# A change to a kernel

A Trainium2 kernel in Tile. Each change is traced through the code before it is run; then its result is given, and at the end why.

## The inputs

From the reference program:

~~~python
D_MODEL = 1024
BATCH = 1
SEQ = 512
DEPTH = 2
GLA_HEADS = 4
GLA_DK = 64
GLA_DV = 128
GLA_GATE_RANK = 16
GLA_GATE_TEMP = 16.0
GLA_CHUNK = 64
NSA_HEADS = 8
NSA_KV_GROUPS = 2
NSA_HPG = NSA_HEADS // NSA_KV_GROUPS
NSA_DH = 64
NSA_CMP_BLOCK = 32
NSA_CMP_STRIDE = 16
NSA_CMP_HIDDEN = 128
NSA_SEL_BLOCK = 64
NSA_TOPN = 16
NSA_WINDOW = 512
NSA_QBLOCK = 128
NSA_BRANCHES = 3
SGU_WIDTH = 2 * D_MODEL
SGU_GROUPS = 8
SGU_CHUNK = 128
FFN_HIDDEN = 4 * D_MODEL
NORM_EPS = 1e-6
NEG_BIG = -1e30
POS_BIG = 1e30
EVEN_PROJ_SIZES = (GLA_HEADS * GLA_DK, GLA_HEADS * GLA_DK, GLA_HEADS * GLA_DV, GLA_GATE_RANK, GLA_HEADS * GLA_DV, NSA_HEADS * NSA_DH, NSA_KV_GROUPS * NSA_DH, NSA_KV_GROUPS * NSA_DH, NSA_KV_GROUPS * NSA_DH, NSA_KV_GROUPS * NSA_DH, NSA_KV_GROUPS * NSA_DH, NSA_KV_GROUPS * NSA_DH, NSA_HEADS * NSA_BRANCHES)
EVEN_PROJ_WIDTH = sum(EVEN_PROJ_SIZES)
EVEN_MIX_WIDTH = GLA_HEADS * GLA_DV + NSA_HEADS * NSA_DH
DEPTH_2 = 1
HEAD_DIM = 64
N_HEADS_B = 4
def setup_inputs(seed=0):
    out = dict(first_inputs(seed))
    for name, value in second_inputs(seed + 1).items():
        if name != "x":
            out[name + "_2"] = value
    return out
def setup_inputs(seed=0):
    import zlib
    import numpy as np
    out = dict(_drawn_inputs(seed))
    spreads = {}
    factors = {'nsa_gate_b': 4.701,
     'o_ln_g': 3.8,
     'o_ln_b': 8.0,
     'b_ada_2': 6.216,
     'norm_mix_2': 8.0,
     'norm_ffn_2': 8.0,
     'norm_final_2': 2.781}
    for name, (base, spread) in spreads.items():
        noise = np.random.default_rng([zlib.crc32(name.encode()), seed]).standard_normal(out[name].shape)
        drawn = base * np.exp(spread * noise) if base else spread * noise
        out[name] = jnp.asarray(drawn.astype(out[name].dtype))
    for name, factor in factors.items():
        out[name] = (out[name] * factor).astype(out[name].dtype)
    return out
~~~

## The kernel

This version passes the check below. Parts that the changes do not touch are left out, as marked.

~~~python
from contextlib import ExitStack, nullcontext
import numpy as np
import concourse.bacc as _bacc
import concourse.bass as bass
import concourse.tile as tile
from concourse import mybir
from concourse.bass_utils import run_bass_kernel_spmd
F32 = mybir.dt.float32
F32R = mybir.dt.float32r
BF = mybir.dt.bfloat16
U32 = mybir.dt.uint32
AF = mybir.ActivationFunctionType
ALU = mybir.AluOpType
AX = mybir.AxisListType
PSUM = bass.MemoryType.PSUM
P = 128
T = 512
NT = 4
# ... lines 19 to 22 left out
E_GQ, E_GK, E_GV, E_GLR, E_GR, E_NQ = 0, 256, 512, 1024, 1040, 1552
E_KC, E_VC, E_KS, E_VS, E_KW, E_VW, E_NG = 2064, 2192, 2320, 2448, 2576, 2704, 2832
# ... lines 25 to 30 left out
def plan():
    u = []
    def fm(tag, name, layer, cols, k0=0, kc=KD):
        u.append((tag, name, layer, k0, kc, np.asarray(cols)))
# ... lines 35 to 44 left out
    tm = np.concatenate([_r(E_VS), _r(E_VW), _r(E_NG, 24), _r(E_GLR, 16)])
    for k0, kc in ((0, 3), (3, 3), (6, 2)):
# ... lines 47 to 137 left out
WMAX = 1024
HALVES = ((0, 256), (256, 512))
def build_consts():
    i = np.arange(P)
    q, k = i[:, None], i[None, :]
    parts = {}
# ... lines 144 to 159 left out
    for name, a in parts.items():
        a = np.asarray(a, np.float32).reshape(P, -1)
        off[name] = (n, a.shape[1])
        cols.append(a)
# ... lines 164 to 170 left out
VEC_SIZES.update(ln_g=16, ln_b=16, nmix=8, nffn=8, nfin=8, b_ada=48, bf=4,
                 gn=4, ngb=24, posk=16, posv=16, w2k=128, w2v=64)
VEC_OFF = {}
_n = 0
for _k, _v in VEC_SIZES.items():
# ... lines 176 to 182 stand in the diff
    def norm(a0, b0, a1, b1, d0, e0, c1, d1, e1):
        return (((a0, 0), (b0, 0), (99, 0)), ((a1, 1), (b1, 1), (d0, 0), (e0, 0), (c1, 1)), ((d1, 1), (e1, 1)))
    k0, k1 = (tuple((k, i) for k in range(KD)) for i in range(2))
# ... lines 186 to 194 left out
class Kernel:
# ... lines 196 to 199 left out
        self.pbufs = {}
# ... lines 201 to 206 left out
    def unit(self, tag):
        nc = self.nc
        t, _, _, _, kc, cols = self.plan[self.pos]
# ... lines 210 to 212 left out
        raw, hi, lo = (self.turned(r).tile([P, WMAX], dt, tag="w", name=f"w{r}{self.pos}")
# ... lines 214 to 222 left out
    def split(self, hi, lo, src):
        self.nc.scalar.copy(hi, src)
        self.nc.vector.tensor_tensor(lo, src, hi.bitcast(F32), ALU.subtract)
    def mm3(self, out, s, m, start, stop):
        mm = self.nc.tensor.matmul
        mm(out, s[0], m[0], start=start, stop=False)
        mm(out, s[0], m[1], start=False, stop=False)
        self.gemm = mm(out, s[1], m[0], start=False, stop=stop).ins
    def bank(self, ps, name, tag=None):
        if tag is None:
            self.turn = (self.turn + 1) % 2
            tag = "go"[self.turn] if self.wide else "g"
        return ps.tile([P, T], F32, tag=tag, name=f"{name}{self.pos}", bufs=self.pbufs[tag])
    def fm_unit(self, w, x, ps):
        kc, n = w[0].shape[1], w[0].shape[2]
# ... lines 238 to 243 left out
    def fm(self, tag, x):
        return next(self.fm_unit(self.unit(tag), x, self.ps))
    def head(self, tag, x, tm=False, more=()):
        ps = self.ps
        ws, extra = [], []
        outs = [self.bank(ps, f"h{j}_", "go"[j % 2]) for j in range(4)]
        outs += [self.bank(ps, f"h{j}_", "s") for j in range(4, 4 + len(more))]
        def step(i):
            t0, t1 = HALVES[i]
            n = KD if more else KD - 2 * i
            order = [(k, j) for k in range(n) for j in range(4)]
            order += [(k, j) for j in range(4) for k in range(n, KD)]
            for k, j in order:
                while len(ws) < 4:
                    ws.append(self.unit(tag))
                w = [ws[k // 2][e][:, k % 2] for e in range(2)]
                if not tm:
                    self.mm3(outs[j][:, t0:t1], tuple(w[e][:, j * P:(j + 1) * P] for e in range(2)),
                             (x[0][:, k, t0:t1], x[1][:, k, t0:t1]), k == 0, k == KD - 1)
                    yield 1
                elif j < 2:
                    c = 2 * i + j
                    self.mm3(outs[c], tuple(x[e][:, k, c * P:(c + 1) * P] for e in range(2)), w, k == 0, k == KD - 1)
                    yield 2
            for j, t in enumerate(more):
                if i == 0:
                    extra.append(self.unit(t))
                for k in range(KD):
                    self.mm3(outs[4 + j][:, t0:t1], tuple(w[:, k] for w in extra[j]), (x[0][:, k, t0:t1], x[1][:, k, t0:t1]),
                             k == 0, k == KD - 1)
                    yield 1
        return outs, step
    def tail(self, parts, evac):
        first = min(p[2] for p in parts)
        def step(i):
# ... lines 279 to 306 left out
        for at, part in sorted(events, key=lambda e: e[0]):
# ... lines 308 to 312 left out
    def tm(self, tag, x, ksplit, n, cls=False, pairs=((0, 1), (2, 3))):
        ws = [self.unit(tag) for _ in ksplit]
        for pair in pairs:
            outs = {i: self.bank(self.ps, f"t{i}_") for i in pair}
            k = 0
            for w, kc in zip(ws, ksplit):
                for kk in range(kc):
                    for i in pair:
                        if cls:
                            s = tuple(x[j][:, k].rearrange("p (l r) -> p r l", r=4)[:, i] for j in range(2))
                        else:
                            s = tuple(x[j][:, k, i * P:(i + 1) * P] for j in range(2))
                        self.mm3(outs[i][:, :n], s, (w[0][:, kk], w[1][:, kk]), k == 0, k == KD - 1)
                    k += 1
            for i in pair:
                yield i, outs[i]
    def stat_add(self, ss, src, j, last=KD - 1):
# ... lines 330 to 336 left out
        if j < last:
            nc.gpsimd.tensor_tensor(ss["acc"], ss["acc"], sq, ALU.add)
            return
        with self.tc.high_priority(URGENT):
            nc.vector.tensor_tensor(ss["acc"], ss["acc"], sq, ALU.add)
    def stat_sum(self, ss):
# ... lines 343 to 351 stand in the diff
        nc = self.nc
        n = out.shape[1]
        t = self.small.tile([P, NT], F32, tag="ph", name="ph", bufs=3)
        nc.vector.tensor_scalar(t[:, :n], src, mul, add, ALU.mult, ALU.add)
        nc.gpsimd.tensor_tensor(out, t[:, :n], self.mhalf[:, :n], ALU.pow)
    def col_to_bc(self, o, cols):
        for i in range(cols.shape[1]):
            self.mark = self.nc.tensor.matmul(o[:, i * P:(i + 1) * P], cols[:, i:i + 1].to_broadcast([P, P]), self.ident,
                                              start=True, stop=True).ins
    def rstd(self, ss):
        col = self.small.tile([P, 2], F32, tag="rcol", name="rcol", bufs=4)
        with self.tc.high_priority(URGENT):
            self.pow_half(col, ss["ps"], 1.0 / D, EPS)
# ... lines 365 to 369 left out
    def vec(self, name, i=None):
        o, n = VEC_OFF[name]
        if i is not None:
            o, n = o + i, 1
        return self.vecs[:, o:o + n] if o < NVEC else self.vecs0[:, o - NVEC:o - NVEC + n]
    def cst(self, name):
        o, n = self.coff[name]
        if o < NCONST:
            return self.consts[:, o:o + n]
        return self.consts0[:, o - NCONST:o - NCONST + n]
    def region(self, pool, dt=F32R):
        return pool.tile([P, KD, T], dt, tag="a", name=f"a{self.pos}")
    def pair(self, pool):
        return self.region(pool), self.region(pool)
# ... lines 384 to 387 left out
    def bridge(self, m, gname, ss, s2, x, nxt, rb, col, i):
# ... lines 389 to 392 left out
        _, b = self.rstd(ss)
# ... lines 394 to 397 left out
                t = self.tmp.tile([P, 256], F32, tag="pn", name="pn")
# ... lines 399 to 412 left out
    def shifted(self, x, b, g, sh, i):
        nc = self.nc
        t0, t1 = HALVES[i]
        for k in range(KD):
            yield
            s = self.mod[:, sh * 8 + k:sh * 8 + k + 1]
            t = self.tmp.tile([P, 256], F32, tag="pn", name="mi")
            nc.vector.scalar_tensor_tensor(t, self.h[:, k, t0:t1], g[:, k:k + 1], b, ALU.mult, ALU.mult)
            nc.scalar.activation(x[0][:, k, t0:t1], t, AF.Identity, bias=s)
            nc.vector.scalar_tensor_tensor(x[1][:, k, t0:t1], t, s, x[0][:, k, t0:t1].bitcast(F32), ALU.add, ALU.subtract)
    def boundary(self, tail, bridge, head, where):
        for _ in tail(0):
            pass
        b = [bridge(i) for i in range(2)]
        for step, events in zip((tail(1), head(0), head(1)), where):
            self.woven(step, [(at, b[i]) for at, i in events])
    def run(self):
        tc, nc, a = self.tc, self.nc, self.a
# ... lines 431 to 439 stand in the diff
            self.tmp = pool("tmp", 2)
            self.rings = {r: [pool("w" + r, n)] * n for r, n in RINGS[0]}
            self.A = pool("A", 2)
# ... lines 443 to 447 left out
            self.ident = self.cst("ident")
            self.ones = cp.tile([P, P], F32, name="ones")
            nc.vector.memset(self.ones, 1.0)
            self.mhalf = cp.tile([P, NT], F32, name="mhalf")
            nc.vector.memset(self.mhalf, -0.5)
            self.identb = cp.tile([P, P], BF, name="identb")
# ... lines 454 to 459 stand in the diff
            self.hp = pool("hp", reuse_waits="tile")
            self.mp = pool("mp", reuse_waits="tile")
            self.B = pool("B", 2, reuse_waits="tile")
            self.h = self.hp.tile([P, KD, T], F32, name="h")
            nc.scalar.dma_start(self.h, a["xT"])
            m = self.region(self.mp, F32)
            ss = self.stats()
            def evac0(j, i, o):
                t0, t1 = HALVES[i]
                nc.scalar.copy(m[:, j, t0:t1], o)
                self.stat_add(ss[i], o, j)
            o = self.fm("eo", cat)
            for i, (t0, t1) in enumerate(HALVES):
                evac0(0, i, o[:, t0:t1])
            tail = self.tail([([self.unit("eo") for _ in range(7)], cat, 1)], evac0)
# ... lines 475 to 477 left out
            tail, ss = self.mixer2(tail, m, post, ss)
            self.swiglu(tail, ss)
            assert self.pos == len(self.plan)
# ... lines 481 to 486 stand in the diff
            x = self.pair(self.A)
            self.consts0 = nb.tile([P, a["consts"].shape[1] - NCONST], F32, name="consts0")
            self.vecs0 = nb.tile([P, a["vecs"].shape[1] - NVEC], F32, name="vecs0")
            qs = nb.tile([P, 2, 4, T], F32R, name="qs")
            khh = [[nb.tile([P, T], F32R, name=f"khh{i}{g}") for g in range(2)] for i in range(2)]
            klo = [[nb.tile([P, T], F32R, name=f"klo{i}{g}") for g in range(2)] for i in range(2)]
            ntm = nb.tile([P, NT, 40], F32, name="ntm")
            vhl = nb.tile([P, NT, 4, P], F32R, name="vhl")
            hid = [nb.tile([P, 2, 32], F32, name=f"hidg{i}") for i in range(2)]
            kc = [nb.tile([P, 64], F32R, name=f"kc{i}") for i in range(2)]
            vcmp = [nb.tile([P, 2, 4, 64], F32R, name=f"vcmp{e}") for e in range(2)]
            zero = nb.tile([P, 32], F32, name="zero")
            nc.gpsimd.memset(zero, 0.0)
# ... lines 500 to 506 stand in the diff
                    if k < 2:
                        first.append(self.unit(("kc", "vc")[k]))
                nc.sync.dma_start(self.consts, a["consts"][:, :NCONST])
# ... lines 510 to 512 left out
                for k in range(KD):
                    self.scaled(x, xin[:, k], k, self.vec("ng00", k), 0, T)
                    for i, (t0, t1) in enumerate(HALVES):
# ... lines 516 to 522 stand in the diff
                for i, (t0, t1) in enumerate(HALVES):
                    self.stat_sum(ss[i])
                    c, b = self.rstd(ss[i])
                    nc.vector.tensor_copy(col[:, 2 * i:2 * i + 2], c)
                    nc.scalar.copy(rb[:, t0:t1], b)
                stk = []
                for i, o in enumerate(outs):
                    t = cb.tile([P, T], F32, name=f"cT{i}")
                    nc.vector.tensor_mul(t, o, rb)
# ... lines 532 to 535 left out
                    stk.append(s)
                def compressed(i):
                    blk = cb.tile([P, 16, 2, 31], F32, name=f"blk{i}")
                    pos = self.vec("posk" if i == 0 else "posv")
                    v = stk[i].rearrange("p g (n s) -> p s g n", s=16)
                    for half in range(2):
                        for g in range(2):
# ... lines 543 to 549 stand in the diff
                    nc.gpsimd.memset(hid[i], 0.0)
                    self.gelu(hid[i][:, :, 0:31], hp[:, :62], cb)
                for i in range(6):
                    if i >= 4:
                        compressed(i - 4)
# ... lines 555 to 557 left out
                    for g in range(2):
                        u, v = (slice(e * 64, e * 64 + 64) for e in (g, 1 - g))
                        t = cb.tile([P, T], F32, tag="qt", name="qt", bufs=3)
                        if i < 4:
                            nc.vector.scalar_tensor_tensor(t[u], o[u], 0.125, rb[u], ALU.mult, ALU.mult)
                        else:
                            nc.vector.tensor_mul(t[u], o[u], rb[u])
                        nc.scalar.dma_start(t[v], t[u])
                        hi = qs[:, g, i] if i < 4 else khh[i - 4][g]
                        nc.scalar.copy(hi, t)
                        if i < 4:
                            nc.vector.tensor_tensor(qs[v, g, i], t[v], hi[v].bitcast(F32), ALU.subtract)
                        else:
                            nc.vector.tensor_tensor(klo[i - 4][g], t, hi.bitcast(F32), ALU.subtract)
                for i, o in self.tm("ntm", x, (3, 3, 2), 296):
                    t = cb.tile([P, 256], F32, tag="qt", name="vt", bufs=3)
                    nc.scalar.activation(t, o[:, :256], AF.Copy, scale=col[:, i:i + 1])
# ... lines 575 to 581 stand in the diff
                    nc.scalar.copy(kc[g][:, :32], o[:, g * 32:g * 32 + 32])
                    u, v = (slice(e * 64, e * 64 + 64) for e in (g, 1 - g))
                    nc.vector.tensor_tensor(kc[g][u, 32:], o[u, g * 32:g * 32 + 32], kc[g][u, :32].bitcast(F32), ALU.subtract)
# ... lines 585 to 591 stand in the diff
                                         start=True, stop=True)
                for i in range(4):
                    r = slice(32 * i, 32 * i + 32)
                    self.split(vcmp[0][r, :, i], vcmp[1][r, :, i], o[r, :128].rearrange("p (g d) -> p g d", g=2))
            wk = ctx.enter_context(tc.tile_pool(name="nwk", bufs=3, reuse_waits="tile"))
# ... lines 597 to 613 stand in the diff
        t = pool.tile([P, 62], F32, tag="ge", name="ge", bufs=2)
        nc.scalar.activation(t, z, AF.Square)
        nc.vector.tensor_scalar(t, t, 0.044715, 1.0, ALU.mult, ALU.add)
        nc.vector.tensor_mul(t, t, z)
        nc.scalar.activation(t, t, AF.Exp, scale=-2.0 * float(np.sqrt(2.0 / np.pi)))
# ... lines 619 to 628 stand in the diff
        gt = nb.tile([P, NT, 24], F32, name="gates")
        nc.vector.tensor_tensor(gt, ntm[:, :, 0:24], self.vec("ngb").unsqueeze(1).to_broadcast([P, NT, 24]), ALU.add)
        nc.scalar.activation(gt, gt, AF.Exp, scale=-1.0)
        nc.vector.tensor_scalar_add(gt, gt, 1.0)
# ... lines 633 to 716 stand in the diff
                    lo = (h % 2) * 64
                    t = ob[lo:lo + 64, h // 2]
# ... lines 719 to 724 stand in the diff
        for kb in range(nk):
            nc.tensor.transpose(pt[:, kb * P:(kb + 1) * P], p[:, kb * P:(kb + 1) * P], self.ident)
        n = nk * P
        if eng % 2 == 0:
            nc.scalar.copy(pts[:, :n], pt[:, :n])
        else:
            nc.vector.tensor_copy(pts[:, :n], pt[:, :n])
        for kb in range(nk):
            nc.tensor.matmul(o, pts[:, kb * P:(kb + 1) * P], v(kb), start=kb == 0, stop=kb == nk - 1)
    def log_sigmoid(self, out, z, wk, n):
        nc = self.nc
        t = wk.tile([P, n], F32, tag="b" if n == T else "a", name="ls1", bufs=2 if n == T else 1)
        u = wk.tile([P, n], F32, tag="b", name="ls2", bufs=2 if n == T else 1)
        nc.vector.tensor_scalar(u, z, 0.0, None, ALU.min)
        nc.vector.scalar_tensor_tensor(t, u, 2.0, z, ALU.mult, ALU.subtract)
        nc.scalar.activation(t, t, AF.Exp)
        nc.scalar.activation(t, t, AF.Ln, bias=self.ones[:, 0:1])
        nc.vector.tensor_tensor(out, u, t, ALU.subtract)
    def gla(self, x, col, rb, ntm, gb, wk):
        nc, a = self.nc, self.a
        gk = gb.tile([P, 2, T], F32, name="gk")
        gq = gb.tile([P, 4, T], F32, name="gq")
        nc.gpsimd.memset(gq, 0.0)
        wg = gb.tile([17, 256], F32, name="wg")
        nc.gpsimd.dma_start(wg, a["wgate"])
        rs = gb.tile([P, NT, T], F32, tag="gv", name="reset")[:, 0]
        nc.gpsimd.memset(rs, 1.0)
        nc.gpsimd.memset(rs.rearrange("p (n s) -> p n s", s=64)[:, :, 0:1], 0.0)
        at = gb.tile([P, NT, P], F32, name="at")
        nc.gpsimd.memset(at, 0.0)
# ... lines 755 to 790 stand in the diff
            t = wk.tile([P, T], F32, tag="b", name="e1")
            nc.vector.tensor_tensor(t.rearrange("p (n s) -> p n s", s=64), last.to_broadcast([P, 8, 64]), b3, ALU.subtract)
            nc.scalar.activation(t, t, AF.Exp, scale=1.0 / 16.0)
            nc.vector.tensor_mul(t, t, gk[:, i])
            o = self.bank(self.ps, "ktp", "g")
            for c in range(NT):
                nc.tensor.transpose(o[:, c * P:(c + 1) * P], t[:, c * P:(c + 1) * P], self.ident)
            nc.vector.tensor_copy(ktok[:, :, i], o.rearrange("p (c d) -> p c d", c=NT))
            t = wk.tile([P, T], F32, tag="b", name="e2")
            nc.scalar.activation(t, b[:, i], AF.Exp, scale=1.0 / 16.0)
            for e in range(2):
                r = slice(e * 64, e * 64 + 64)
                nc.vector.tensor_mul(gq[r, 2 * i + e], gq[r, 2 * i + e], t[r])
# ... lines 804 to 865 stand in the diff
            wk = ctx.enter_context(tc.tile_pool(name=f"fw{l}", bufs=3, reuse_waits="tile"))
            if l == 0:
                self.ada = ctx.enter_context(tc.tile_pool(name="ada", bufs=2, reuse_waits="tile"))
            x = self.pair(self.B)
            rb = self.rb_tile()
            outs, head = self.head("w1", x, more=("w1",) * 2)
            s2 = self.stats(ss)
            self.boundary(tail, lambda i: self.bridge(m, post, ss[i], s2, x, f"ng{l}2", rb, None, i), head, PLACES[f"ffn{l}"])
            m = self.region(self.mp, F32)
            def w1():
                y = self.region(self.A)
# ... lines 877 to 908 left out
        for _ in range(units):
# ... lines 910 to 915 left out
    def modulation(self, step):
# ... lines 917 to 926 left out
        lo, hi = (48 * (step + i - 1) // 7 for i in range(2))
# ... lines 928 to 932 left out
    def sgu(self, tail, m, post, ss):
        tc, nc, a = self.tc, self.nc, self.a
        with ExitStack() as ctx:
            vp = ctx.enter_context(tc.tile_pool(name="vp", bufs=1, reuse_waits="tile"))
            wk = ctx.enter_context(tc.tile_pool(name="gw", bufs=2, reuse_waits="tile"))
            x = self.pair(self.B)
            rb = self.rb_tile()
            col = vp.tile([P, NT], F32, name="colg")
            outs, head = self.head("sv", x, tm=True)
# ... lines 942 to 950 left out
            stats = vp.tile([P, NT, 4, 6], F32, name="bst")
# ... lines 952 to 957 left out
            rs = vp.tile([P, NT], F32, name="rs")
# ... lines 959 to 1013 left out
    def mixer2(self, tail, m, post, ss):
        tc, nc, a = self.tc, self.nc, self.a
        slopes = [2.0 ** (-8.0 * h / 12.0) for h in range(1, 13)]
        with ExitStack() as ctx:
            vp = ctx.enter_context(tc.tile_pool(name="v2", bufs=1, reuse_waits="tile"))
            wk = ctx.enter_context(tc.tile_pool(name="wk2", bufs=2, reuse_waits="tile"))
            st = ctx.enter_context(tc.tile_pool(name="st2", bufs=4, reuse_waits="tile"))
# ... lines 1021 to 1031 left out
            outs, head = self.head("kq", x, more=("ka",) * 2)
# ... lines 1033 to 1048 left out
            def kq(k, q):
                r = self.region(self.A)
                ks, qs = [], []
# ... lines 1052 to 1062 left out
            def scores(s, q, k, lo, i0, n, k0, stop=True):
                r = slice(lo, lo + 64)
                q = tuple(t[r, i0:i0 + P] for t in q)
                k = tuple(t[r, k0:k0 + n] for t in k)
                mm = nc.tensor.matmul
                mm(s, q[0], k[0], start=True, stop=False)
                mm(s, q[0], k[1], start=False, stop=False)
                mm(s, q[1], k[0], start=False, stop=stop)
# ... lines 1071 to 1109 left out
            pairs = {}
# ... lines 1111 to 1118 left out
            SM = [None] + [vp.tile([P, 4, 4], F32, name=f"SM{g}") for g in (1, 2)]
# ... lines 1120 to 1122 left out
            def classes():
                for g in (1, 2):
                    dist = self.cst(f"dist{g}")
                    for hh in range(4):
                        h = 4 * g + hh
                        lo = (h % 2) * 64
# ... lines 1129 to 1138 left out
                        for r in range(4):
                            nc.scalar.activation(p[:, r * P:(r + 1) * P], L[:, r], AF.Exp, bias=MX[g][:, r, hh:hh + 1],
                                                 accum_out=SM[g][:, r, hh:hh + 1])
                        pts = wk.tile([P, T], F32, tag="pts", name="pts12")
# ... lines 1143 to 1151 left out
            def natural():
                dist = self.cst("dist0")
                for i in range(NT):
# ... lines 1155 to 1157 left out
                    ks, qs = pairs["a"]
# ... lines 1159 to 1161 left out
                    for h in range(4):
# ... lines 1163 to 1167 left out
                        nc.scalar.activation(p[:, :n], L[:, :n], AF.Exp, bias=nat[:, i, 256 + h:257 + h],
                                             accum_out=nat[:, i, 260 + h:261 + h])
# ... lines 1170 to 1174 left out
            def merge():
# ... lines 1176 to 1210 left out
                for c in range(2):
# ... lines 1212 to 1215 left out
                    lo = ya[1][:, c].rearrange("p (l r) -> p r l", r=4)
# ... lines 1217 to 1220 left out
            def forgetting():
                for h in range(4):
                    lo = (h % 2) * 64
                    if h % 2 == 0:
                        ob = vp.tile([P, NT, 264], F32, tag="nat", name="ob2")[:, :, :P]
# ... lines 1226 to 1230 left out
                    sums = st.tile([P, NT], F32, tag="sums", name="sumsf")
# ... lines 1232 to 1243 left out
                        mx = st.tile([P, 1], F32, tag="mx", name="mxf")
# ... lines 1245 to 1287 left out
        ss = self.stats()
# ... lines 1289 to 1298 left out
    def swiglu(self, tail, ss):
        tc, nc = self.tc, self.nc
        with ExitStack() as ctx:
            wk = ctx.enter_context(tc.tile_pool(name="w3", bufs=3, reuse_waits="tile"))
# ... lines 1303 to 1361 left out
    for _, name, layer, k0, kc, cols in plan():
        w = i[name][layer][k0 * P:(k0 + kc) * P]
        c0, n = int(cols[0]), len(cols)
# ... lines 1365 to 1406 left out
~~~

## The check

Each version is built for the chip and then run in the instruction-level simulator with its race detector on. The run must end, and the outputs must be finite and agree with the reference within bounds. A version can fail by a data race, a semaphore race, a deadlock, NaN or inf, wrong values, a read of memory that it has not written, or a refusal by the build. The simulator fills memory that was never written with NaN and refuses most reads of bytes that still belong to an earlier tile. Tile gives a tile its slot at its first write; tiles of one tag take their slots in the order in which the code first writes them, while other ready work may be reordered; a deadlock over slots is found when the kernel is built.

## Change 1, to the kernel above

~~~diff
--- before.py
+++ after.py
@@ -176,7 +176,8 @@
     VEC_OFF[_k] = (_n, _v)
     _n += _v
 NVEC = VEC_OFF["gn"][0]
-SEQUENCE = "gnnnnn" + "gn" * 13 + "0gn1gn2gn3"
+SEQUENCE = ("Acgc Acgcg CT AgTgP ATgP AgTP AgTgP ATgP ATgP AgTPg ATgP0 A0TgP0 AT1P1 ATgP12 AT2P2 ATgP03 A1T3Ps2 sT3P s3Ps"
+            .replace(" ", ""))
 RINGS = (("raw", 3), ("hi", 4), ("lo", 4)), (("hi", 3), ("lo", 3))
 URGENT = 300
 def bridge_places():
@@ -343,9 +344,9 @@
         for i in range(2):
             self.mark = self.nc.tensor.matmul(ss["ps"][:, i:i + 1], ss["acc"][:, i * P:(i + 1) * P], self.ones[:, 0:1],
                                               start=True, stop=True).ins
-    def stats(self, ss=None):
+    def stats(self, ss=None, tags="ss"):
         if ss is None:
-            n = [self.bank(self.ps, f"n{i}_", "s") for i in range(2)]
+            n = [self.bank(self.ps, f"n{i}_", tags[i]) for i in range(2)]
             return [{"n": t, "ps": t[:, 256:258], "tag": ""} for t in n]
         return [{"n": s["n"], "ps": s["n"][:, 258:260], "tag": "b"} for s in ss]
     def pow_half(self, out, src, mul, add):
@@ -431,9 +432,6 @@
         with ExitStack() as ctx:
             def pool(name, bufs=1, **kw):
                 return ctx.enter_context(tc.tile_pool(name=name, bufs=bufs, **kw))
-            self.ps = pool("ps", 2, space=PSUM)
-            for tag, n in (("g", 2), ("o", 2), ("s", 4)):
-                self.pbufs[tag] = n
             cp = pool("const")
             self.small = pool("small", 2)
             self.rbp = pool("rbp", 1)
@@ -454,6 +452,8 @@
             self.causb = cp.tile([P, P], BF, name="causb")
             self.mod = cp.tile([P, 48], F32, name="mod")
             cat = self.layer0_mix()
+            self.ps = pool("ps", 2, space=PSUM, reuse_waits="tile")
+            self.pbufs = {"g": 2, "o": 2, "s": 4}
             self.wide = True
             for r, n in RINGS[1]:
                 self.rings[r] = self.rings[r] + [pool(f"w{r}2", n, reuse_waits="tile")] * n
@@ -481,6 +481,8 @@
     def layer0_mix(self):
         tc, nc, a = self.tc, self.nc, self.a
         with ExitStack() as ctx:
+            self.ps = ctx.enter_context(tc.tile_pool(name="ps0", bufs=1, space=PSUM))
+            self.pbufs = {"g": 2, "o": 1, "a": 1, "b": 1, "x": 1, "y": 1, "c": 1}
             nb = ctx.enter_context(tc.tile_pool(name="nsa", bufs=1))
             col = nb.tile([P, NT], F32, name="col0")
             rb = self.rb_tile()
@@ -500,7 +502,7 @@
             with ExitStack() as cctx:
                 cb = cctx.enter_context(tc.tile_pool(name="cmp", bufs=1))
                 xin = cb.tile([P, KD, T], F32, name="xin")
-                ss = self.stats()
+                ss = self.stats(tags="xy")
                 first = []
                 for k, n in ((0, 1), (1, 1), (2, 2), (4, 2), (6, 2)):
                     nc.sync.dma_start(xin[:, k:k + n], a["xT"][:, k:k + n])
@@ -516,7 +518,7 @@
                         self.stat_add(ss[i], xin[:, k, t0:t1], k)
                 nc.vector.tensor_copy(self.identb, self.ident)
                 nc.vector.tensor_copy(self.causb, self.cst("causneg"))
-                outs = [self.bank(self.ps, f"kvc{i}", "o") for i in range(2)]
+                outs = [self.bank(self.ps, f"kvc{i}", "ab"[i]) for i in range(2)]
                 for k in range(KD):
                     for w, o in zip(first, outs):
                         self.mm3(o, (w[0][:, k], w[1][:, k]), (x[0][:, k], x[1][:, k]), k == 0, k == KD - 1)
@@ -543,7 +545,7 @@
                             nc.vector.tensor_tensor(
                                 blk[:, 8 * half:8 * half + 8, g], v[:, 0:16:2, g, half:half + 31],
                                 pos[:, 8 * half:8 * half + 8].unsqueeze(2).to_broadcast([P, 8, 31]), ALU.add)
-                    hp = self.bank(self.ps, "hid", "s")
+                    hp = self.bank(self.ps, "hid", "xy"[i])
                     for l in range(16):
                         nc.tensor.matmul(hp[:, :62], w1[i][:, l], blk[:, l].rearrange("p g n -> p (g n)"),
                                          start=l == 0, stop=l == 15)
@@ -575,7 +577,7 @@
                     nc.scalar.activation(ntm[:, i], o[:, 256:296], AF.Copy, scale=col[:, i:i + 1])
                     t = t.rearrange("p (b d) -> p b d", b=4)
                     self.split(vhl[:, i, :, 0:64], vhl[:, i, :, 64:128], t)
-                o = self.bank(self.ps, "kcp", "s")
+                o = self.bank(self.ps, "kcp", "x")
                 for g in range(2):
                     nc.tensor.matmul(o[:, g * 32:g * 32 + 32], self.vec("w2k"), hid[0][:, g], start=True, stop=True)
                 for g in range(2):
@@ -585,7 +587,7 @@
                     nc.vector.tensor_copy(kc[g][v, 32:], zero[v])
                 for e in range(2):
                     nc.gpsimd.memset(vcmp[e].bitcast(F32), 0.0)
-                o = self.bank(self.ps, "vcp", "s")
+                o = self.bank(self.ps, "vcp", "y")
                 for g in range(2):
                     for i in range(4):
                         nc.tensor.matmul(o[32 * i:32 * i + 32, g * 64:(g + 1) * 64], hid[1][:, g], self.vec("w2v"),
@@ -597,17 +599,19 @@
             ob = wk.tile([P, 4, T], F32, name="ob", bufs=1)
             gb = ctx.enter_context(tc.tile_pool(name="gla", bufs=1, reuse_waits="tile"))
             gw = ctx.enter_context(tc.tile_pool(name="glw", bufs=2, reuse_waits="tile"))
-            gla = self.gla(x, col, rb, ntm, gb, gw)
-            nsa = self.nsa_attention(qs, khh, klo, ntm, vhl, kc, vcmp, nb, wk, ob)
-            cat = None
+            gla, heads = self.gla(x, col, rb, ntm, gb, gw)
+            parts = dict(zip("cCATP", self.nsa_attention(qs, khh, klo, ntm, vhl, kc, vcmp, nb, wk, ob)))
+            parts["g"] = gla
+            parts.update(zip("0123", heads))
+            def pairs():
+                for c in range(4):
+                    self.split(self.cat[0][:, 4 + c], self.cat[1][:, 4 + c], ob[:, c])
+                    yield
+            parts["s"] = pairs()
+            self.cat = None
             for step in SEQUENCE:
-                if step == "g":
-                    cat = next(gla)
-                elif step == "n":
-                    next(nsa)
-                else:
-                    c = int(step)
-                    self.split(cat[0][:, 4 + c], cat[1][:, 4 + c], ob[:, c])
+                next(parts[step])
+            cat = self.cat
         return cat
     def gelu(self, out, z, pool):
         nc = self.nc
@@ -619,10 +623,10 @@
         nc.vector.tensor_scalar_add(t, t, 1.0)
         nc.vector.reciprocal(t, t)
         nc.vector.tensor_tensor(out, t.rearrange("p (g n) -> p g n", g=2), z.rearrange("p (g n) -> p g n", g=2), ALU.mult)
-    def scores(self, s, q, hh, lo, stop):
+    def scores(self, s, q, hh, lo, start):
         mm = self.nc.tensor.matmul
-        mm(s, q, hh, start=True, stop=False)
-        mm(s, q, lo, start=False, stop=stop)
+        mm(s, q, hh, start=start, stop=False)
+        mm(s, q, lo, start=False, stop=not start)
     def nsa_attention(self, qs, khh, klo, ntm, vhl, kc, vcmp, nb, wk, ob):
         nc = self.nc
         st = nb
@@ -633,84 +637,106 @@
         nc.vector.reciprocal(gt, gt)
         g3 = gt.rearrange("p t (h b) -> p t h b", b=3)
         pcs = []
-        for i in range(NT):
-            p = wk.tile([P, 8, 32], F32, tag="p", name="pc", bufs=5)
-            pcs.append(p.rearrange("p h c -> p (h c)"))
-            neg = self.cst("cneg").rearrange("p (t c) -> p t c", t=NT)[:, i]
-            msk = self.cst("cmask").rearrange("p (t c) -> p t c", t=NT)[:, i]
+        split_parts = [lambda t=t: wk.tile([P, T], F32R, tag=t, name=t, bufs=4) for t in ("pth", "ptl")]
+        def compressed():
+            for i in range(NT):
+                p = split_parts[i % 2]()[:, :256].bitcast(F32)
+                pcs.append(p)
+                p = p.rearrange("p (h c) -> p h c", h=8)
+                neg = self.cst("cneg").rearrange("p (t c) -> p t c", t=NT)[:, i]
+                msk = self.cst("cmask").rearrange("p (t c) -> p t c", t=NT)[:, i]
+                for g in range(2):
+                    s = self.bank(self.ps, "sc", "g")
+                    for j in range(4):
+                        nc.tensor.matmul(s[:, j * 64:(j + 1) * 64], qs[:, g, j, i * P:(i + 1) * P], kc[g], start=True, stop=True)
+                    sp = s[:, :256].rearrange("p (h e c) -> p h e c", h=4, e=2)
+                    pg = p[:, 4 * g:4 * g + 4]
+                    nc.vector.tensor_tensor(pg, sp[:, :, 0], neg.unsqueeze(1).to_broadcast([P, 4, 32]), ALU.add)
+                    nc.vector.tensor_tensor(pg, pg, sp[:, :, 1], ALU.add)
+                mx = st.tile([P, 8], F32, tag="cmx", name="cmx", bufs=2)
+                nc.vector.tensor_reduce(mx, p, AX.X, ALU.max)
+                nc.gpsimd.tensor_tensor(p, p, mx.unsqueeze(2).to_broadcast([P, 8, 32]), ALU.subtract)
+                nc.scalar.activation(p, p, AF.Exp)
+                if i == 0:
+                    nc.vector.tensor_tensor(p, p, msk.unsqueeze(1).to_broadcast([P, 8, 32]), ALU.mult)
+                sm = st.tile([P, 8], F32, tag="csm", name="csm", bufs=2)
+                nc.vector.tensor_reduce(sm, p, AX.X, ALU.add)
+                nc.vector.tensor_scalar_max(sm, sm, 1e-30)
+                nc.vector.reciprocal(sm, sm)
+                nc.vector.tensor_tensor(sm, sm, g3[:, i, :, 0], ALU.mult)
+                nc.gpsimd.tensor_tensor(p, p, sm.unsqueeze(2).to_broadcast([P, 8, 32]), ALU.mult)
+                yield
+        def compressed_values():
             for g in range(2):
-                s = self.bank(self.ps, "sc", "s")
-                for j in range(4):
-                    nc.tensor.matmul(s[:, j * 64:(j + 1) * 64], qs[:, g, j, i * P:(i + 1) * P], kc[g], start=True, stop=True)
-                sp = s[:, :256].rearrange("p (h e c) -> p h e c", h=4, e=2)
-                pg = p[:, 4 * g:4 * g + 4]
-                nc.vector.tensor_tensor(pg, sp[:, :, 0], neg.unsqueeze(1).to_broadcast([P, 4, 32]), ALU.add)
-                nc.vector.tensor_tensor(pg, pg, sp[:, :, 1], ALU.add)
-            mx = st.tile([P, 8], F32, tag="cmx", name="cmx", bufs=2)
-            nc.vector.tensor_reduce(mx, p, AX.X, ALU.max)
-            nc.vector.tensor_tensor(p, p, mx.unsqueeze(2).to_broadcast([P, 8, 32]), ALU.subtract)
-            nc.scalar.activation(p, p, AF.Exp)
-            nc.vector.tensor_tensor(p, p, msk.unsqueeze(1).to_broadcast([P, 8, 32]), ALU.mult)
-            sm = st.tile([P, 8], F32, tag="csm", name="csm", bufs=2)
-            nc.vector.tensor_reduce(sm, p, AX.X, ALU.add)
-            nc.vector.tensor_scalar_max(sm, sm, 1e-30)
-            nc.vector.reciprocal(sm, sm)
-            nc.vector.tensor_tensor(sm, sm, g3[:, i, :, 0], ALU.mult)
-            nc.vector.tensor_tensor(p, p, sm.unsqueeze(2).to_broadcast([P, 8, 32]), ALU.mult)
+                pt = self.bank(self.ps, "ptc", "g")
+                for i in range(NT):
+                    nc.tensor.transpose(pt[:, i * P:(i + 1) * P], pcs[i][:, g * P:(g + 1) * P], self.ident)
+                ph, pl = (t() for t in split_parts)
+                self.split(ph, pl, pt)
+                v = [t[:, g].rearrange("p h d -> p (h d)") for t in vcmp]
+                for e in range(2):
+                    o = self.bank(self.ps, "oc", "g")
+                    self.mm3(o, tuple(t[:, e * P:(e + 1) * P] for t in v), (ph, pl), True, True)
+                    nc.scalar.copy(ob[:, 2 * g + e], o)
             yield
-        for g in range(2):
-            pt = self.bank(self.ps, "ptc", "s")
-            for i in range(NT):
-                nc.tensor.transpose(pt[:, i * P:(i + 1) * P], pcs[i][:, g * P:(g + 1) * P], self.ident)
-            ph, pl = (wk.tile([P, T], F32R, tag=t, name=t, bufs=4) for t in ("pth", "ptl"))
-            self.split(ph, pl, pt)
-            v = [t[:, g].rearrange("p h d -> p (h d)") for t in vcmp]
-            for e in range(2):
-                o = self.bank(self.ps, "oc", "o")
-                self.mm3(o, tuple(t[:, e * P:(e + 1) * P] for t in v), (ph, pl), True, True)
-                nc.scalar.copy(ob[:, 2 * g + e], o)
-        yield
+        halves = self.bank(self.ps, "halves", "c").rearrange("p (e n) -> p e n", e=2)
+        todo = [(h, b) for h in range(8) for b in range(2)]
+        probs, parts = {}, {}
+        def score_steps():
+            for h, b in todo:
+                g, j = h // 4, h % 4
+                ss = self.bank(self.ps, "sn3_", "a"), self.bank(self.ps, "sn2_", "b")
+                ss = {3: ss[0], 2: ss[1][:, :384], 1: halves[:, 0], 0: ss[1][:, 384:]}
+                def scores(i, start):
+                    n = (i + 1) * P
+                    self.scores(ss[i], qs[:, g, j, i * P:(i + 1) * P], khh[b][g][:, :n], klo[b][g][:, :n], start)
+                for i in (3, 2, 1):
+                    scores(i, True)
+                for i in (3, 2, 1, 0):
+                    nc.tensor.matmul(ss[i][:, i * P:(i + 1) * P], self.identb, self.causb, start=i == 0, stop=i > 0)
+                scores(0, False)
+                rs = st.tile([P, NT], F32, tag="sums", name="sums", bufs=3)
+                ps = {}
+                for i in (3, 2, 1, 0):
+                    n = (i + 1) * P
+                    mx = st.tile([P, 1], F32, tag="mx", name="mx", bufs=4)
+                    nc.vector.tensor_reduce(mx, ss[i], AX.X, ALU.max, negate=True)
+                    ps[i] = wk.tile([P, n], F32, tag=f"p{i}", name="pn", bufs=2)
+                    nc.scalar.activation(ps[i], ss[i], AF.Exp, bias=mx, accum_out=rs[:, i:i + 1])
+                    if i % 2 == 0:
+                        r = rs[:, i:i + 2]
+                        nc.vector.reciprocal(r, r)
+                        for k in (i + 1, i):
+                            nc.gpsimd.tensor_scalar(ps[k], ps[k], rs[:, k:k + 1], g3[:, k, h, 1 + b:2 + b], ALU.mult, ALU.mult)
+                probs[h, b] = ps
+                yield
         place = ((0, 0), (1, 0), (2, 0), (1, 384))
-        for h in range(8):
-            g, j = h // 4, h % 4
-            o = self.bank(self.ps, "on", "o")
-            for b in range(2):
-                ps = []
-                rs = st.tile([P, NT], F32, tag="sums", name="sums", bufs=3)
-                for i in range(NT):
-                    n = (i + 1) * P
-                    s = self.bank(self.ps, "sn", "s")
-                    self.scores(s[:, :n], qs[:, g, j, i * P:(i + 1) * P], khh[b][g][:, :n], klo[b][g][:, :n], False)
-                    nc.tensor.matmul(s[:, n - P:n], self.identb, self.causb, start=False, stop=True)
-                    mx = st.tile([P, 1], F32, tag="mx", name="mx", bufs=4)
-                    nc.vector.tensor_reduce(mx, s[:, :n], AX.X, ALU.max, negate=True)
-                    p = wk.tile([P, T], F32, tag="p", name="pn", bufs=5)
-                    nc.scalar.activation(p[:, :n], s[:, :n], AF.Exp, bias=mx, accum_out=rs[:, i:i + 1])
-                    ps.append(p)
-                    if i % 2:
-                        r = rs[:, i - 1:i + 1]
-                        nc.vector.reciprocal(r, r)
-                        for k in (i - 1, i):
-                            n = (k + 1) * P
-                            nc.gpsimd.tensor_scalar(ps[k][:, :n], ps[k][:, :n], rs[:, k:k + 1], g3[:, k, h, 1 + b:2 + b],
-                                                    ALU.mult, ALU.mult)
-                pts = [self.bank(self.ps, f"pt{e}_", "s") for e in range(3)]
-                parts = []
+        def transpose_steps():
+            for k in todo:
+                ps = probs.pop(k)
+                parts[k] = []
                 for e, kbs in enumerate(((0,), (1, 3), (2,))):
+                    n = 256 if e == 2 else T
+                    pt = self.bank(self.ps, f"pt{e}_", "xy"[e]) if e < 2 else halves[:, 1]
                     for kb in kbs:
                         c0 = place[kb][1]
                         for i in range(kb, NT):
                             c = c0 + (i - kb) * P
-                            nc.tensor.transpose(pts[e][:, c:c + P], ps[i][:, kb * P:(kb + 1) * P], self.ident)
-                    n = 256 if e == 2 else T
-                    ph, pl = (wk.tile([P, T], F32R, tag=t, name=t, bufs=4) for t in ("pth", "ptl"))
-                    self.split(ph[:, :n], pl[:, :n], pts[e][:, :n])
-                    parts.append((ph, pl))
+                            nc.tensor.transpose(pt[:, c:c + P], ps[i][:, kb * P:(kb + 1) * P], self.ident)
+                    ph, pl = (t() for t in split_parts)
+                    self.split(ph[:, :n], pl[:, :n], pt)
+                    parts[k].append((ph, pl))
+                yield
+        def value_steps():
+            for h, b in todo:
+                ptp = parts.pop((h, b))
+                if b == 0:
+                    o = self.bank(self.ps, "on", "o")
                 for kb in range(NT):
                     e, c0 = place[kb]
                     n = T - kb * P
                     for q in range(2):
-                        nc.tensor.matmul(o[:, kb * P:], vhl[:, kb, 2 * b + g], parts[e][q][:, c0:c0 + n],
+                        nc.tensor.matmul(o[:, kb * P:], vhl[:, kb, 2 * b + h // 4], ptp[e][q][:, c0:c0 + n],
                                          start=b == 0 and kb == 0 and q == 0, stop=b == 1 and q == 1,
                                          skip_group_check=True)
                 if b:
@@ -719,6 +745,7 @@
                     for half in range(2):
                         nc.vector.tensor_tensor(t, t, o[half * 64:half * 64 + 64], ALU.add)
                 yield
+        return compressed(), compressed_values(), score_steps(), transpose_steps(), value_steps()
     def pv(self, o, p, nk, wk, v, eng, pt):
         nc = self.nc
         pts = wk.tile([P, T], F32, tag="pts", name="pts")
@@ -755,36 +782,29 @@
         S = gb.tile([P, 2, 8, P], F32, name="S")
         for i in range(2):
             nc.gpsimd.memset(S[:, i, 0], 0.0)
-        glrT = wk.tile([P, T], F32, tag="a", name="glrT", bufs=1)[:17]
-        nc.vector.memset(glrT, 1.0)
-        o = self.bank(self.ps, "glrp", "g")
-        for i in range(NT):
-            nc.tensor.transpose(o[:16, i * P:(i + 1) * P], ntm[:, i, 24:40], self.ident)
-        nc.vector.tensor_copy(glrT[:16], o[:16])
         bk = gb.tile([P, 4, T], F32, tag="bk", name="bk")
         b, ktok = bk[:, 0:2], bk[:, 2:4].rearrange("p i (c d) -> p c i d", c=NT)
         decay = gb.tile([P, 2, 8], F32, name="decay")
-        for i in range(2):
-            o = self.bank(self.ps, "zg", "o")
-            nc.tensor.matmul(o, wg[:, i * P:(i + 1) * P], glrT, start=True, stop=True)
-            self.log_sigmoid(b[:, i], o, wk, T)
-            nc.vector.tensor_tensor_scan(b[:, i], rs, b[:, i], 0.0, ALU.mult, ALU.add)
-        yield
-        for i in range(2):
-            nc.vector.tensor_mul(gk[:, i], self.fm("gk", x), rb)
-        yield
-        for i in range(2):
+        gv = []
+        gr = []
+        def queries(i):
             o = self.fm("gq", x)
             for e in range(2):
                 r = slice(e * 64, e * 64 + 64)
                 nc.vector.scalar_tensor_tensor(gq[r, 2 * i + e], o[r], 0.125, rb[r], ALU.mult, ALU.mult)
-        yield
-        gv = gb.tile([P, NT, T], F32, tag="gv", name="gv")
-        for i, o in self.tm("gv", x, (2, 2, 2, 2), 512):
-            nc.scalar.activation(gv[:, i], o, AF.Copy, scale=col[:, i:i + 1])
-            if i % 2:
-                yield
-        for i in range(2):
+        def decays():
+            glrT = wk.tile([P, T], F32, tag="a", name="glrT", bufs=1)[:17]
+            nc.vector.memset(glrT, 1.0)
+            o = self.bank(self.ps, "glrp", "g")
+            for i in range(NT):
+                nc.tensor.transpose(o[:16, i * P:(i + 1) * P], ntm[:, i, 24:40], self.ident)
+            nc.vector.tensor_copy(glrT[:16], o[:16])
+            for i in range(2):
+                o = self.bank(self.ps, "zg", "g")
+                nc.tensor.matmul(o, wg[:, i * P:(i + 1) * P], glrT, start=True, stop=True)
+                self.log_sigmoid(b[:, i], o, wk, T)
+                nc.vector.tensor_tensor_scan(b[:, i], rs, b[:, i], 0.0, ALU.mult, ALU.add)
+        def decayed(i):
             b3 = b[:, i].rearrange("p (n s) -> p n s", s=64)
             last = b3[:, :, 63:64]
             nc.scalar.activation(decay[:, i], last.rearrange("p n o -> p (n o)"), AF.Exp, scale=1.0 / 16.0)
@@ -804,62 +824,88 @@
             t = wk.tile([P, T], F32, tag="b", name="e3")
             nc.scalar.activation(t, b[:, i], AF.Exp, scale=-1.0 / 16.0)
             nc.vector.tensor_mul(gk[:, i], gk[:, i], t)
-            yield
-        for i in range(2):
-            ds = [self.bank(self.ps, "ds", "s") for e in range(2)]
+        def states(i):
+            ds = [self.bank(self.ps, "ds", "g") for e in range(2)]
             for n in range(7):
                 c, half = n // 2, (n % 2) * 64
                 for j in range(2):
                     nc.tensor.matmul(ds[n % 2][j * 64:(j + 1) * 64, c * P:(c + 1) * P],
                                      ktok[half:half + 64, c, i, j * 64:(j + 1) * 64],
-                                     gv[half:half + 64, c, (2 * i + j) * P:(2 * i + j + 1) * P], start=True, stop=True)
+                                     gv[0][half:half + 64, c, (2 * i + j) * P:(2 * i + j + 1) * P], start=True, stop=True)
             for n in range(7):
                 c = n // 2
                 nc.vector.scalar_tensor_tensor(S[:, i, n + 1], S[:, i, n], decay[:, i, n:n + 1],
                                                ds[n % 2][:, c * P:(c + 1) * P], ALU.mult, ALU.add)
+        def steps():
+            for i in range(2):
+                nc.vector.tensor_mul(gk[:, i], self.fm("gk", x), rb)
+                yield
+            decays()
             yield
-        gr = gb.tile([P, 4, T], F32, tag="bk", name="gr")
-        for i in range(4):
-            o = self.fm("gr", x)
-            nc.vector.tensor_mul(gr[:, i], o, rb)
-            t = wk.tile([P, T], F32, tag="a", name="sig", bufs=1)
-            nc.scalar.activation(t, gr[:, i], AF.Exp, scale=-1.0)
-            nc.scalar.activation(t, t, AF.Ln, bias=self.ones[:, 0:1])
-            nc.scalar.activation(t, t, AF.Exp, scale=-1.0)
-            nc.vector.tensor_mul(gr[:, i], gr[:, i], t)
+            queries(0)
             yield
+            queries(1)
+            yield
+            gv.append(gb.tile([P, NT, T], F32, tag="gv", name="gv"))
+            tm = self.tm("gv", x, (2, 2, 2, 2), 512, pairs=((0,), (1,), (2,), (3,)))
+            for n in range(NT):
+                if n < 2:
+                    decayed(n)
+                    yield
+                i, o = next(tm)
+                nc.scalar.activation(gv[0][:, i], o, AF.Copy, scale=col[:, i:i + 1])
+                yield
+            for i in range(2):
+                states(i)
+                yield
+            gr.append(gb.tile([P, 4, T], F32, tag="bk", name="gr"))
+            for i in range(4):
+                o = self.fm("gr", x)
+                g = gr[0][:, i]
+                nc.vector.tensor_mul(g, o, rb)
+                t = wk.tile([P, T], F32, tag="a", name="sig", bufs=1)
+                nc.scalar.activation(t, g, AF.Exp, scale=-1.0)
+                nc.scalar.activation(t, t, AF.Ln, bias=self.ones[:, 0:1])
+                nc.scalar.activation(t, t, AF.Exp, scale=-1.0)
+                nc.vector.tensor_mul(g, g, t)
+                yield
         gm = self.cst("gmask").bitcast(U32).unsqueeze(1).to_broadcast([P, NT, P])
-        cat = self.pair(self.A)
-        for h in range(4):
+        def head(h):
             i = h // 2
+            g = gr[0][:, h]
             o = self.bank(self.ps, "atp", "g")
             for c in range(NT):
                 nc.tensor.matmul(o[:, c * P:(c + 1) * P], gk[:, i, c * P:(c + 1) * P],
                                  gq[:, h, c * P:(c + 1) * P], start=True, stop=True)
-            A = at
-            nc.vector.copy_predicated(A, gm, o.rearrange("p (c t) -> p c t", c=NT))
+            nc.vector.copy_predicated(at, gm, o.rearrange("p (c t) -> p c t", c=NT))
+            yield
             o = self.bank(self.ps, "gop", "g")
             for c in range(NT):
-                nc.tensor.matmul(o[:, c * P:(c + 1) * P], gv[:, c, h * P:(h + 1) * P], A[:, c], start=True, stop=False)
+                nc.tensor.matmul(o[:, c * P:(c + 1) * P], gv[0][:, c, h * P:(h + 1) * P], at[:, c], start=True, stop=False)
                 for e in range(2):
                     n = 2 * c + e
                     nc.tensor.matmul(o[:, n * 64:(n + 1) * 64], S[:, i, n], gq[:, h, n * 64:(n + 1) * 64],
                                      start=False, stop=e == 1)
-            nc.vector.scalar_tensor_tensor(gr[:, h], gr[:, h], self.vec("gn", h), o, ALU.mult, ALU.mult)
+            nc.vector.scalar_tensor_tensor(g, g, self.vec("gn", h), o, ALU.mult, ALU.mult)
             sq = wk.tile([P, T], F32, tag="a", name="gsq", bufs=1)
             nc.scalar.activation(sq, o, AF.Square)
+            yield
             gs = self.bank(self.ps, "gsum", "g")
             for c in range(NT):
                 nc.tensor.matmul(gs[:, c:c + 1], sq[:, c * P:(c + 1) * P], self.ones[:, 0:1],
                                  start=True, stop=True)
-            rc = self.small.tile([P, NT], F32, tag="rcol4", name="grc", bufs=1)
+            rc = self.small.tile([P, NT], F32, tag="rcol4", name="grc", bufs=4)
             self.pow_half(rc, gs[:, :4], 1.0 / 128.0, EPS)
+            yield
             o = self.bank(self.ps, "cbg", "g")
             self.col_to_bc(o, rc)
             t = wk.tile([P, T], F32, tag="b", name="goh")
-            nc.vector.tensor_mul(t, gr[:, h], o)
-            self.split(cat[0][:, h], cat[1][:, h], t)
-            yield cat
+            nc.vector.tensor_mul(t, g, o)
+            if self.cat is None:
+                self.cat = self.pair(self.A)
+            self.split(self.cat[0][:, h], self.cat[1][:, h], t)
+            yield
+        return steps(), [head(h) for h in range(4)]
     def ffn(self, l, tail, m, post, ss):
         tc, nc = self.tc, self.nc
         with ExitStack() as ctx:
~~~

### Trace

1. The hunks in order.
   - `SEQUENCE`: a new step string.
   - `stats(tags=...)`: layer 0 takes PSUM tags x and y.
   - `run`: pool `ps` now opens after `layer0_mix`, with tags g2/o2/s4.
   - `layer0_mix`: pool `ps0` with tags g2,o,a,b,x,y,c; `kvc`, `hid`, `kcp` and `vcp` are retagged.
   - Driver: a `parts` dictionary of generators, plus `pairs()`.
   - `scores`: takes `start`.
   - `nsa_attention`: five generators, a shared bank `halves`, tags p0..p3, `pcs` in pth/ptl, and some tensor_tensor work moved to gpsimd.
   - `gla`: `steps()` plus four `head(h)` generators, `rcol4` bufs=4, single-bank `tm` pairs.

2. PSUM count. `ps0` has 2+1+1+1+1+1+1 = 8 banks, the eight the Trainium skill's PSUM page gives. The later pool also has 2+2+4 = 8, and opens after the `with ExitStack()` that holds `ps0` has closed. No overlap. The printed layer-0 calls use only g,o,a,b,x,y,c. Whether an omitted layer-0 line asks for "s" cannot be seen.

3. x/y/a/b reuse in the prologue. The stats tiles (x, y) are last read by `nc.scalar.copy(rb[:, t0:t1], b)`, or by the `rstd` products. `hid` takes x and y afterwards, then `kcp` x and `vcp` y, each after `self.gelu` has read the previous one. In a one-slot tag each tile waits for one whose readers stand earlier. Closed.

4. Step counts by hand. The string has A in "Acgc", "Acgcg" and 14 further groups, 16 in all. T: one in "CT", 14, one in "sT3P", so 16. P: 14+1+1 = 16. `todo` has 8*2 = 16. c is 4 = NT, and C is 1. Each of 0,1,2,3 occurs 4 times, and `head` has 4 yields. s occurs 4 times. g: `steps()` yields 2+1+2+(2+2+1+1)+2+4 = 17, and the string has 17. No StopIteration.

5. Does any consumer come before its producer? T1 follows A1 and P1 follows T1; later, A(n+2), T(n+1), P(n) is the order. C follows c4 and precedes P2, the first step to add into `ob`. g14 makes `gr`, and the first 0 comes after it. Head 1 starts after g15, head 2 after g16, head 3 after g17. `self.cat` appears at the fourth 0, after g17, so `x`'s last reader (`self.fm("gr", x)`) is already written; the two slots of pool A can then turn over. s1 comes after that 0, with heads 0 to 6 of `ob` done. s4 follows P16, which completes `ob[:, 3]`. Closed.

6. GLA order. `rs` (tag gv) is last read in `decays()` (g3), and `gv` is first written at g7. `bk` is last read in `states(1)` (g13), and `gr` is first written at g14. `decayed(0)` at g6 and `decayed(1)` at g8 need `gq`, `gk` and `b` from g1 to g5. Units are requested as gk, gk, gq, gq, gv×4, gr×4, the old order. The four gv units fill hi 4 and lo 4, and no other unit is requested before g11 finishes with them.

7. `at` is one tile, written in step a and read in step b. The string gives 0a 0b, 1a 1b, 2a 2b, 3a 3b, with 2a after 1b and 3a after 2b. The four `rcol4` slots cover at most three live tiles (0c, 1c, 2c before 0d).

8. Tag "a" in `glw` has one slot. Between 0b (writes `gsq`) and 0c (reads it) stands g15, which writes `sig`. Does it lock? The `sig` Exp waits for the gsum matmul. That matmul needs `gsq` and a g bank. The g bank comes from `gop`, read by the scalar_tensor_tensor and Square in 0b, or from the gr bank, read by `tensor_mul(g, o, rb)`. Neither depends on `sig`. P9, in between, reads T9's parts. No cycle; the same holds for 1b, g16, 1c.

9. pth and ptl have 4 slots, each T takes 3, and T(n+1) is written before P(n). First trips: pcs take 2 of each tag, C the other 2. T1 reuses pcs[0], pcs[2] and C's first, all read by C. T2.e0 takes C's second, and T2.e1 waits for P1's matmuls on T1.e0. P1 needs T1's parts, `vhl` and bank o only. T2's transposes need banks x, y and halves, emptied by T1's splits, not T2's. In strict program order g5's matmuls could stand before P1 behind weight work blocked on ACT. Other ready work may pass a write without a slot, so P1 is reachable. Middle: T3.e1 waits for P2, which needs only T2. T16.e1 waits for P15, likewise. No dependency cycle.

10. p tags. Two score steps are live (A1, A2, then T1 before A3), and bufs=2 holds them. Bytes: 2*(512+1024+1536+2048) = 10240, against 5*2048 = 10240 before. `rcol4` adds 3*32 = 96 bytes, each slot being padded to 32. The transposes read `ps[i][:, kb*P:...]` with kb<=i, inside (i+1)*P columns.

11. Written bits in bank b. `scores(2, True)` starts cols 0:384, and the mask for i=2 adds into 256:384 and stops. Then mask i=0 has start=True at 384:512. The Trainium skill's PSUM page says this clears bits over the whole bank but leaves data. Group 2 is complete by then. `scores(0, False)` adds onto the mask in 384:512, where the bits were just set, and its lo matmul has stop=True. Values are right.

12. Bank c. Scores i=1 fill `halves[:, 0]` and T's e=2 fills `halves[:, 1]`. A transpose between the start and the mask of i=1 would clear bits and lose a partial sum. T stands outside A's group in the code, and both are TensorE accesses to one tile in one bank, kept in queue order. `gop` already needs that order: its start=True for c+1 must not pass the S matmuls of c. Closed by the queue order.

13. Collisions. ACT's Exp on `ss[2]` and DVE's reduce on `ss[0]` share bank b, a read against a read that the PSUM page says collides. Both lie in one tile, and same-bank pairs of two engines in one tensor are serialized. The same applies to halves.

14. Sums. The i order is 3,2,1,0. At i=2 `rs[:, 2:4]` is complete, at i=0 `rs[:, 0:2]`; each `ps[k]` is scaled by its own column.

15. New gpsimd operands: `p`, `mx` and `sm` are all SBUF, so the no-PSUM rule holds. The mask multiply is dropped for i>0. Rows from 128 up have at least one visible block (block 0 ends at 31), so Exp of about -1e30 minus the max is 0 wherever `cneg` masks. The `cneg` contents are omitted, but only rows below 31 have nothing visible, and they are in i=0. `pcs` is F32 data in an F32R tile, transposed as F32.

16. Weighing. No fault was found. The riskiest access is T(n+1)'s second split into pth/ptl, waiting on the later-written P(n). It closes because `ptp = parts.pop((h, b))` reads only T(n)'s tiles. Next is the shared bank b, closed by `start=i == 0` after the mask of i=2. Omitted lines (a stray tag "s", or another `rcol4`) are the remaining doubt. The forecast is a pass.

Verdict before the run: it passes the check (chance of passing: 82 in 100).

### Result

The version passed the check. It also gave the right result on a Trainium2 chip.

## Why change 1 passed

A near version deadlocked:

~~~text
DeadlockException: Deadlock detected!
Tile whi16_1428 (needed by I-1431, InstTensorCopy from kernel.py::219) is waiting for a slot of tag 'w' of pool 'whi' (bufs=4); all of that tag's slots are held by whi12_988, whi13_1196, whi14_1299, whi15_1422.
Tile sn3_14_1237 (needed by I-1239, InstMatmult from kernel.py::628) is waiting for a slot of tag 'a' of pool 'ps0' (bufs=1); all of that tag's slots are held by sn3_13_1068.
Tile wraw19_1966 (needed by I-1969, InstDMACopy from kernel.py::218) is waiting for a slot of tag 'w' of pool 'wraw' (bufs=3); all of that tag's slots are held by wraw16_1427, wraw17_1433, wraw18_1439.
[cut]
~~~

From that version to this one (the hunks that bear on the fault; 5 others are left out):

~~~diff
--- before.py
+++ after.py
@@ -177,5 +177,5 @@
     _n += _v
 NVEC = VEC_OFF["gn"][0]
-SEQUENCE = ("Acgc AcgTc AgTCgP ATgP AgTgP AgTgP ATgP ATgP AgTPg ATgP0 A0TgP0 AT1P1 ATgP12 AT2P2 ATgP03 A1T3Ps2 sT3P s3Ps"
+SEQUENCE = ("Acgc Acgcg CT AgTgP ATgP AgTP AgTgP ATgP ATgP AgTPg ATgP0 A0TgP0 AT1P1 ATgP12 AT2P2 ATgP03 A1T3Ps2 sT3P s3Ps"
             .replace(" ", ""))
 RINGS = (("raw", 3), ("hi", 4), ("lo", 4)), (("hi", 3), ("lo", 3))
@@ -638,9 +638,10 @@
         g3 = gt.rearrange("p t (h b) -> p t h b", b=3)
         pcs = []
+        split_parts = [lambda t=t: wk.tile([P, T], F32R, tag=t, name=t, bufs=4) for t in ("pth", "ptl")]
         def compressed():
             for i in range(NT):
-                p = wk.tile([P, (2 + i // 2) * P], F32, tag=f"p{1 + i // 2}", name="pc", bufs=2)
-                p = p[:, :256].rearrange("p (h c) -> p h c", h=8)
-                pcs.append(p.rearrange("p h c -> p (h c)"))
+                p = split_parts[i % 2]()[:, :256].bitcast(F32)
+                pcs.append(p)
+                p = p.rearrange("p (h c) -> p h c", h=8)
                 neg = self.cst("cneg").rearrange("p (t c) -> p t c", t=NT)[:, i]
                 msk = self.cst("cmask").rearrange("p (t c) -> p t c", t=NT)[:, i]
~~~

The tightest place is slot lifetime around `pcs`, which only `C` reads. In the near version `pcs` shared tags p1 and p2 (bufs=2) with the probabilities. By the code, p1 is first written in the order A1, pcs[0], pcs[1], A2. A2's p1 therefore waits for C, and C needs pcs[3]. The p2 order is A1, A2, pcs[2], pcs[3], so pcs[3] waits for T2, which reads A2's p1. That is a cycle.

The message fits: `sn3_14_1237` waits for tag a, held by `sn3_13_1068`. By the unit names these are likely A4 and A3, so A3 could not drain its scores. The message does not print the p1/p2 pair, and part of it is cut.

The passing version writes `p = split_parts[i % 2]()[:, :256].bitcast(F32)`. This takes two of four slots in each of pth and ptl; C takes the other two. "CT" puts T1 after C, so T1's parts reuse slots whose readers are already written. The p tags then hold only A steps, and T(n+1) stands before A(n+3), so two slots suffice. The rule of first-write order per tag comes from the task's statement of Tile, the lifetimes from the code.

The trace in hindsight. The forecast was right. Steps 9 and 10 decided it: slots of pth/ptl, and two live score steps per p tag. The recounts hold: 16 each of A, T and P, 17 g, four each of c, 0 to 3 and s, and 10240 bytes on both sides. Step 2 left open whether an omitted layer-0 line asks for tag "s", and step 15 rested on the unseen contents of `cneg`; the pass settles both for the simulator run, and the chip result was right too. Step 11 rightly closed the order in bank b with `start=i == 0`.

To carry over. When generators are interleaved over shared tags, list the first writes of each tag in code order and check that no tile closes a cycle by waiting for a reader that itself needs a later tile of a full tag. Long-lived tiles such as `pcs` are the first to place.
